# A change to a kernel

A Trainium2 kernel in Tile. Each change is traced through the code before it is run; then its result is given, and at the end why.

## The inputs

From the reference program:

~~~python
D_MODEL = 1024
BATCH = 1
SEQ = 256
DEPTH = 2
N_A = DEPTH // 2
N_B = DEPTH - N_A
N_META = 16
POOL_WINDOWS = (2, 4, 8, 16)
N_POOL_GROUPS = len(POOL_WINDOWS)
POOL_GROUP_DIM = D_MODEL // N_POOL_GROUPS
MAX_WINDOW = max(POOL_WINDOWS)
N_HEADS = 8
QK_NOPE_DIM = 128
QK_ROPE_DIM = 64
V_HEAD_DIM = 128
Q_LORA_RANK = 384
KV_LORA_RANK = 256
ROPE_THETA = 10000.0
ATTN_SCALE = (QK_NOPE_DIM + QK_ROPE_DIM) ** -0.5
Q_BLOCK = 128
N_EXPERT_GROUPS = 4
EXPERTS_PER_GROUP = 8
N_EXPERTS = N_EXPERT_GROUPS * EXPERTS_PER_GROUP
TOP_K_IN_GROUP = 2
D_EXPERT = 256
MOE_GROUP_ROWS = 256
RMS_EPS = 1e-6
NEG_INF = -1e30
D_FF = 2816
NORM_EPS = 1e-6
NSA_HEADS = 8
NSA_KV_HEADS = 2
NSA_GROUP = NSA_HEADS // NSA_KV_HEADS
NSA_HEAD_DIM = 64
CMP_BLOCK = 32
CMP_STRIDE = 16
SEL_BLOCK = 64
SEL_TOPK = 16
WINDOW = 512
FORCE_SCORE = 1e4
SSD_HEADS = 16
SSD_HEAD_DIM = 64
SSD_D_INNER = SSD_HEADS * SSD_HEAD_DIM
SSD_GROUPS = 2
SSD_STATE = 128
SSD_CONV = 4
SSD_CHUNK = 128
SSD_NORM_EPS = 1e-5
def setup_inputs(seed=0):
    out = dict(first_inputs(seed))
    for name, value in second_inputs(seed + 1).items():
        if name != "x":
            out[name + "_2"] = value
    return out
def setup_inputs(seed=0):
    import zlib
    import numpy as np
    out = dict(_drawn_inputs(seed))
    spreads = {}
    factors = {'b_q_norm': 3.362,
     'router_g_bias': 3.202,
     'a_cmp_pe_k_2': 191.128,
     'a_cmp_pe_v_2': 8.0,
     'c_w1_2': 8.0,
     'c_w2_2': 8.0,
     'c_ln_b_2': 5.739,
     'c_k_k_2': 7.438}
    for name, (base, spread) in spreads.items():
        noise = np.random.default_rng([zlib.crc32(name.encode()), seed]).standard_normal(out[name].shape)
        drawn = base * np.exp(spread * noise) if base else spread * noise
        out[name] = __import__('jax').numpy.asarray(drawn.astype(out[name].dtype))
    for name, factor in factors.items():
        out[name] = (out[name] * factor).astype(out[name].dtype)
    return out
~~~

## The kernel

This version passes the check below. Parts that the changes do not touch are left out, as marked.

~~~python
import math
from contextlib import ExitStack, contextmanager
import numpy as np
import concourse.bass as bass
import concourse.tile as tile
from concourse import mybir
F32 = mybir.dt.float32
R32 = mybir.dt.float32r
BF16 = mybir.dt.bfloat16
I32 = mybir.dt.int32
AF = mybir.ActivationFunctionType
OP = mybir.AluOpType
AX = mybir.AxisListType
PSUM = bass.MemoryType.PSUM
P = 128
D = 1024
S = 256
NM = 16
L = S + NM
KD = D // P
NE = 32
CAP = 32
NG = NE // 4
NF = 22
NEG = -1e30
def blocks(w):
# ... lines 27 to 32 stand in the diff
        out.append(np.ascontiguousarray(b[i:i + 16].transpose(1, 0, 2)).reshape(-1))
    return np.concatenate(out)
def pad_cols(w, n):
    return np.concatenate([w, np.zeros((w.shape[0], n - w.shape[1]), w.dtype)], 1)
def cols(v):
    v = np.asarray(v).reshape(-1)
    return v.reshape(-1, P).T
VECS1 = [("a_norm", 8), ("a_scale", 8), ("kv_norm", 8), ("kv_lat", 2), ("b_norm", 8), ("q_norm", 3),
         ("ffn0", 8), ("ffn1", 8)]
TAB = [("ident", 128), ("pcol", 8)]
# ... lines 43 to 49 stand in the diff
XT = 8
WINDOWS = (2, 4, 8, 16)
def offsets(spec):
    out, o = {}, 0
    for n, k in spec:
# ... lines 55 to 57 left out
def tables():
    i = np.arange(P)
    inv = 10000.0 ** (-np.arange(0, 64, 2, dtype=np.float32) / np.float32(64))
    ang = np.arange(L, dtype=np.float32)[:, None] * inv.astype(np.float32)[None, :]
# ... lines 62 to 66 left out
    t = {
        "ident": np.eye(P),
        "mask": np.where(np.arange(L)[None, :] - 144 <= i[:, None], 0.0, NEG),
# ... lines 70 to 74 left out
    t["cmask"] = ok.reshape(P, 32)
    t["cadd"] = np.where(ok, 0.0, NEG).reshape(P, 32)
    t["upto"] = i[:, None] <= i[None, :]
    t["after"] = i[:, None] > i[None, :]
    same = (i[:, None] // 64) == (i[None, :] // 64)
# ... lines 80 to 85 left out
    return {name: np.concatenate([t[n].astype(np.float32) for n, _ in tab], 1)
            for name, tab in (("tab", TAB), ("taba", TABA), ("tabm", TABM), ("tabr", TABR))}
def bands():
    s, t = np.arange(L)[:, None], np.arange(L)[None, :]
    out = []
    for o, n, m in ((0, P, 144), (P, P, 144), (2 * P, 16, 16)):
# ... lines 92 to 94 left out
        out.append(pad_rows(b.reshape(n, -1), P))
    out.append((np.arange(P)[:, None] < np.arange(P)[None, :]).astype(np.float32))
    return np.ascontiguousarray(np.concatenate(out, 1))
def fm(a):
    n, d = a.shape
    return np.ascontiguousarray(a.T.reshape(d // P, P, n).transpose(1, 0, 2))
def pack1(a):
# ... lines 102 to 105 left out
    v = [a["a_norm"][0], a["a_scale"][0], a["kv_norm"], a["kv_lat_norm"], a["b_norm"][0], a["b_q_norm"][0],
# ... lines 107 to 110 left out
    o["a_w"] = np.ascontiguousarray(a["a_w"][0].reshape(4, 2, P, 256).transpose(2, 0, 1, 3)).reshape(-1)
    r = np.concatenate([a["router_g"], a["router_e"]], 2)
    o["wr"] = np.ascontiguousarray(r.reshape(2, KD, P, 36).transpose(2, 0, 1, 3))
    o["br"] = np.concatenate([a["router_g_bias"], a["router_e_bias"]], 1)
    gu = np.concatenate([a["w_gate"], a["w_up"]], 3).reshape(2, NG, 4, 2, 4, P, 512)
# ... lines 116 to 125 stand in the diff
        o[f"w_o{g}"] = blocks(a["b_w_o"][0][512 * g:512 * g + 512])
    return o
VECS2 = [("final", 8)] + [(f"n{l}{i}", 8) for l in range(2) for i in range(6)] + [
    ("conv", 48), ("convb", 12), ("dskip", 8), ("ssdn", 8), ("mu", 48), ("w0", 8), ("a0", 8), ("kk", 8), ("ka", 8),
    ("rk", 8), ("lnb", 8)]
def ffn_gu(g, u):
    K, M = g.shape
    b = np.stack([w.reshape(K // P, P, M // P, P).transpose(2, 0, 1, 3) for w in (g, u)], 1)
    return tiles(b.reshape(-1, P, P))
def rows_major(w):
    K, M = w.shape
    return np.ascontiguousarray(w.reshape(-1, 2048 // M, P, M).transpose(0, 2, 1, 3)).reshape(-1)
def pad_rows(w, n):
    return np.concatenate([w, np.zeros((n - w.shape[0], w.shape[1]), w.dtype)], 0)
def pack2(a):
    o = {}
    for l in range(2):
        for f in (1, 2):
            o[f"gu{l}{f}"] = ffn_gu(a[f"ffn{f}_w_gate_2"][l], a[f"ffn{f}_w_up_2"][l])
            o[f"dn{l}{f}"] = blocks(a[f"ffn{f}_w_down_2"][l])
# ... lines 146 to 151 left out
    gd = pad_cols(np.concatenate([pad_cols(w[:, 1280:z0], 32), w[:, d0:]], 1), P)
# ... lines 153 to 155 left out
    o["w_in"] = blocks(np.concatenate([gd] + xz + [kv[0], kv[2], kv[4], kv[1], kv[3], kv[5], w[:, hq]], 1))
    wo = a["ab_w_out_2"][0]
    o["w_outs"] = blocks(wo[512:])
    o["w_outa"] = blocks(wo[hq])
    o["pw1"] = np.ascontiguousarray(np.stack([a[f"a_cmp_w1_{n}_2"][0].reshape(16, P, 64).transpose(1, 0, 2)
                                              for n in "kv"], 1)).reshape(-1)
    o["pw2"] = np.ascontiguousarray(np.stack([a[f"a_cmp_w2_{n}_2"][0] for n in "kv"], 1))
    o["ppe"] = np.ascontiguousarray(np.stack([a[f"a_cmp_pe_{n}_2"][0].reshape(16, P).T for n in "kv"], 1))
# ... lines 164 to 173 left out
    o["cw_k"] = blocks(a["c_w_k_2"][0])
    o["cw_r"] = rows_major(a["c_w_r_2"][0])
    o["cw_v"] = np.ascontiguousarray(a["c_w_v_2"][0].reshape(KD, P, 4, S).transpose(2, 1, 0, 3)).reshape(-1)
    wo = a["c_w_o_2"][0]
    o["cw_o0"], o["cw_o1"] = blocks(wo[:512]), blocks(wo[512:])
    o["cwa1"] = rows_major(np.concatenate([pad_cols(a[f"c_{n}1_2"][0], 128) for n in "wa"], 1))
    o["cg1"] = rows_major(pad_cols(a["c_g1_2"][0], 256))
    o["cwa2"] = np.concatenate([pad_rows(a[f"c_{n}2_2"][0], 128) for n in "wa"], 1).reshape(-1)
    o["cg2"] = blocks(pad_rows(a["c_g2_2"][0], 256))
# ... lines 183 to 185 left out
def setup(tc, st, I):
    c = Ctx()
    c.tc, c.nc, c.I = tc, tc.nc, I
    nc = c.nc
    c.cst = st.enter_context(tc.tile_pool(name="cst", bufs=1))
    c.ps = st.enter_context(tc.tile_pool(name="ps", bufs=1, space=PSUM))
# ... lines 192 to 195 left out
    c.eps6 = c.cst.tile([P, 1], F32, name="eps6")
    nc.vector.memset(c.eps6, 1e-6)
    c.t = {}
    c.places, c.place = [], 0
    c.halves, c.half = [], 0
# ... lines 201 to 209 left out
def wtile(c):
    c.place += 1
    p, tag = c.places[c.place % len(c.places)]
    return p.tile([P, 2048], F32, tag=tag, name="w")
def table(c, pool, name, spec):
    c.t.update(vecs(c, name, spec, pool))
def vecs(c, name, spec, pool):
    off, n = offsets(spec)
    t = pool.tile([P, n], F32, name=name)
    c.nc.sync.dma_start(t, c.I[name])
    return {k: t[:, o:o + w] for k, (o, w) in off.items()}
def bank(c):
    c.n += 1
    c.turn += 1
    i = c.rot[c.turn % len(c.rot)]
    return c.ps.tile([P, 512], F32, tag=f"ps{i}", name=f"p{c.n}")
@contextmanager
def kept(c, n):
    rot, out = c.rot, []
    for i in rot[-n:]:
# ... lines 230 to 232 left out
        out.append(f)
# ... lines 234 to 236 left out
def weave(source, most):
    live, now, n = [], 0.0, 0
    while True:
        while len(live) < most:
            g = source()
            if g is None:
                break
            live.append([now, n, g])
# ... lines 245 to 250 left out
        if y is None:
# ... lines 252 to 255 left out
def wload(c, name, i, n=2048):
    t = wtile(c)
    a = c.I[name]
    c.nc.sync.dma_start(t[:, :n], bass.AP(tensor=a.tensor, offset=a.offset + i * P * 2048, ap=[[n, P], [1, n]]))
    return t
@contextmanager
def halves(c, n):
    with c.tc.tile_pool(name=f"hl{c.n}", bufs=1, side="right") as p:
        old = c.halves
        c.halves = old + [(p, len(old) + i) for i in range(n)]
        yield
        c.halves = old
def split(c, w, o, n=1024, place=None):
    if place is None:
        c.half += 1
        place = c.half
    p, i = c.halves[place % len(c.halves)]
    h = p.tile([P, 1024], R32, tag=f"wh{i}", name="wh")
    l = p.tile([P, 1024], R32, tag=f"wl{i}", name="wl")
    c.last = [c.nc.scalar.activation(h[:, :n], w[:, o:o + n], AF.Copy),
              c.nc.vector.tensor_tensor(l[:, :n], w[:, o:o + n], h[:, :n], op=OP.subtract)]
    return h, l
def mm3(c, out, wh, wl, ah, al, start, stop):
    mm = c.nc.tensor.matmul
    mm(out, wh, ah, start=start, stop=False, skip_group_check=True)
# ... lines 281 to 288 stand in the diff
    def part(self, i, place=None):
# ... lines 290 to 296 stand in the diff
                if i >= n - more:
                    place = self.free + i - (n - more)
                elif i >= n - more - self.free:
                    place = i - (n - more - self.free)
            with ExitStack() as st:
                for b in self.behind:
                    st.enter_context(self.c.tc.issue_after(b.ins))
# ... lines 304 to 309 stand in the diff
        for i in range(n):
# ... lines 311 to 330 stand in the diff
    for m in range(M):
        p = bank(c)
        with ExitStack() as st:
            if then and m == M - 1:
                d.part((M * K - 1) // 8)
                then.ahead(AHEAD)
                for i in c.last:
                    st.enter_context(c.tc.issue_after(i.ins))
            d.col(m, p[:, :N], src)
            evac(m, p[:, :N])
        if late and m:
            late(m - 1)
        if fill:
            fill(m)
    if late:
        late(M - 1)
def toks(N):
    return [(t, t * P, min(P, N - t * P)) for t in range(-(-N // P))]
def rows_rstd(c, pool, xs, n, out):
    nc = c.nc
    s = pool.tile([P, 2], F32, name="ss", bufs=3)
    for i, x in enumerate(xs):
        junk = pool.tile([P, 1024], F32, name="junk")
        nc.scalar.activation(junk[:n, :x.shape[-1]], x, AF.Square, accum_out=s[:n, i:i + 1])
    if len(xs) > 1:
        nc.vector.tensor_tensor(s[:n, :1], s[:n, :1], s[:n, 1:], op=OP.add)
    nc.scalar.activation(out, s[:n, :1], AF.Sqrt, bias=c.eps6[:n], scale=1.0 / D)
    nc.vector.reciprocal(out, out)
def spread(c, pool, p, tk, dim, eps):
    nc = c.nc
    col = pool.tile([P, len(tk)], F32, name="col", bufs=2)
    for n in sorted({n for _, _, n in tk}):
        t = [i for i, _, w in tk if w == n]
# ... lines 364 to 370 left out
def rstd(c, pool, x, K, N, dim, eps, name="rs"):
    nc = c.nc
    tk = toks(N)
    p = bank(c)
    for k in range(K):
        sq = pool.tile([P, N], F32, name="sq" + name, bufs=2)
        nc.scalar.activation(sq, x(k), AF.Square)
        for t, o, n in tk:
            nc.tensor.matmul(p[:n, t:t + 1], sq[:, o:o + n], c.ones[:, :1], start=k == 0 and t == 0,
                             stop=k == K - 1, skip_group_check=True)
    r = pool.tile([P, N], F32, name=name)
    nc.scalar.activation(r, spread(c, pool, p, tk, dim, eps)[:, :N], AF.Copy)
    return r
class Squares:
    def __init__(self, c, pool, K, name="sum"):
        self.c, self.pool, self.K, self.name, self.k = c, pool, K, name, 0
# ... lines 387 to 409 stand in the diff
def parts(c, h, l, x, scale=None):
    nc = c.nc
    if scale is None:
        nc.scalar.activation(h, x, AF.Copy)
        nc.vector.tensor_tensor(l, x, h, op=OP.subtract)
    else:
        nc.scalar.activation(h, x, AF.Copy, scale=scale)
        nc.vector.scalar_tensor_tensor(l, x, scale, h, op0=OP.mult, op1=OP.subtract)
def pool_mixer(c, x, v):
    nc, tc = c.nc, c.tc
    tk = toks(L)
    with ExitStack() as st:
        st.enter_context(halves(c, 2))
        p = st.enter_context(tc.tile_pool(name="pm", bufs=1))
        w = wload(c, "a_w", 0)
        xt = p.tile([P, 3, D], F32, name="xt")
        for t, o, n in tk:
            nc.sync.dma_start(xt[:n, t], c.I["h0t"][o:o + n])
        band = p.tile([P, 4 * 304 + P], F32, name="band")
        nc.sync.dma_start(band, c.I["band"])
        nc.gpsimd.tensor_copy(c.bef, band[:, 4 * 304:])
        c.late()
        xh = p.tile([P, KD, L], R32, name="xh")
        xl = p.tile([P, KD, L], R32, name="xl")
        for k in range(KD):
            parts(c, xh[:, k], xl[:, k], x[:, k], v["a_norm"][:, k:k + 1])
        wp = [split(c, w, o) for o in (0, 1024)]
# ... lines 437 to 439 left out
        z = p.tile([P, 3, D], F32, name="z", bufs=2)
        for u in range(2):
            for t, o, n in tk:
                q = bank(c)
                for j in range(2):
                    g = 2 * u + j
                    for k in range(2):
                        a = slice(j * 512 + k * 256, j * 512 + k * 256 + 256)
                        mm3(c, q[:n, j * 256:j * 256 + 256], xh[:, 2 * g + k, o:o + n], xl[:, 2 * g + k, o:o + n],
# ... lines 449 to 453 left out
        for m in range(KD):
            q = bank(c)
            for t, o, n in tk:
                r = min(144, L - o)
                b = t * 576 + m // 2 * r
                nc.tensor.matmul(q[:, o:o + r], z[:n, t, m * P:m * P + P], band[:n, b:b + r], start=t == 0, stop=t == 2,
                                 skip_group_check=True)
            nc.vector.scalar_tensor_tensor(x[:, m], q[:, :L], v["a_scale"][:, m:m + 1], x[:, m], op0=OP.mult,
                                           op1=OP.add)
def first_of(c, p, out, cand, T, n):
# ... lines 464 to 468 left out
    nc.vector.tensor_reduce(m, k, axis=AX.X, op=OP.min)
    nc.vector.tensor_tensor(out, k, m[:, :, None].to_broadcast([P, T, n]), op=OP.is_equal)
def slots(c, q, tok, sl, rank, E1, E2):
    nc = c.nc
    T = len(tok)
    u = q.tile([P, T, NE], F32, name="su")
    w = q.tile([P, 2, T, NE], F32, name="sw")
    io = c.slot[:, None, :NE].to_broadcast([P, T, NE])
    nc.vector.tensor_scalar(u, rank, float(CAP), 16384.0, op0=OP.is_ge, op1=OP.mult)
    nc.vector.tensor_tensor(u, u, rank, op=OP.add)
    nc.vector.scalar_tensor_tensor(u, io, float(CAP), u, op0=OP.mult, op1=OP.add)
# ... lines 480 to 486 stand in the diff
    with ExitStack() as st:
        st.enter_context(ring(c, MORE[layer]))
        p = st.enter_context(tc.tile_pool(name="moe", bufs=1))
        br = c.br[:, layer]
        hh = p.tile([P, T, D], R32, name="hh")
        hl = p.tile([P, T, D], R32, name="hlo")
        rows = p.tile([P, 4, N], F32, name="rows")
# ... lines 494 to 498 left out
        with ExitStack() as s2:
            q = s2.enter_context(tc.tile_pool(name="route", bufs=1))
# ... lines 501 to 503 left out
            xt = q.tile([P, T, D], F32, name="xt")
# ... lines 505 to 507 left out
            for h in range(2):
# ... lines 509 to 512 left out
                for k in range(4 * h, 4 * h + 4):
                    for t, o, n in tok:
                        nc.tensor.matmul(pl[:n, t * 36:t * 36 + 36], x[:, k, o:o + n], c.wr[:, k],
                                         start=k == 0 and t == 0, stop=k == KD - 1, skip_group_check=True)
# ... lines 517 to 530 left out
            nc.vector.tensor_reduce(gm, g, axis=AX.X, op=OP.max)
# ... lines 532 to 544 left out
            for i, E in enumerate((E1, E2)):
                m = q.tile([P, T], F32, name=f"m{i}")
                nc.vector.tensor_reduce(m, em, axis=AX.X, op=OP.max)
# ... lines 548 to 551 left out
                mx.append(m)
# ... lines 553 to 576 left out
        def experts(lp):
            G = 256
            for gg in range(NG // 2):
                if gg:
                    nc.vector.tensor_scalar(sl[:, :2], sl[:, :2], -float(G), None, op0=OP.add)
                Sm = lp.tile([P, T, G], R32, name="Sm", bufs=2)
# ... lines 583 to 589 left out
                for k in range(KD):
                    xT.append(lp.tile([P, G], F32, name="xT", bufs=XT))
                    pg = bank(c)
                    for t, o, n in tok:
                        for i, hx in enumerate((hh, hl)):
                            nc.tensor.matmul(pg[:, :G], hx[:n, t, k * P:k * P + P], Sm[:n, t],
                                             start=t == 0 and i == 0, stop=t == T - 1 and i == 1)
                    gk = gain[:, k:k + 1]
# ... lines 598 to 603 left out
                for g in (2 * gg, 2 * gg + 1):
                    so = g % 2 * P
                    po = bank(c)
                    for hf in range(2):
                        ws = [moe_tile(c, layer, g, hf * 4 + j) for j in range(4)]
# ... lines 609 to 621 left out
                    ws = [moe_tile(c, layer, g, 8 + j) for j in range(4)]
                    y = [lp.tile([P, 512], F32, name="y", bufs=3) for _ in range(2)]
                    for nh in range(2):
                        py = bank(c)
                        for f in range(2):
                            for j in range(4):
                                nc.tensor.matmul(py[32 * j:32 * j + 32], hT[:, f, 32 * j:32 * j + 32],
                                                 ws[j][:, f * D + nh * 512:f * D + nh * 512 + 512], start=f == 0,
# ... lines 630 to 634 left out
                    sc = lp.tile([P, N], F32, name="sc", bufs=2)
                    s1 = lp.tile([P, N], F32, name="sc1")
                    pc = c.t["pcol"][:, g:g + 1]
                    for i, o in enumerate((s1, sc)):
                        nc.vector.scalar_tensor_tensor(o, rows[:, i], pc, rows[:, 2 + i], op0=OP.is_equal, op1=OP.mult)
                    nc.vector.tensor_tensor(sc, sc, s1, op=OP.add)
                    for k in range(KD):
                        pz = bank(c)
                        nc.tensor.matmul(pz[:, :N], y[k // 4][:, k % 4 * P:k % 4 * P + P], sc, start=True, stop=True)
                        nc.vector.tensor_tensor(x[:, k], x[:, k], pz[:, :N], op=OP.add)
# ... lines 645 to 647 left out
        for t, o, n in tok:
            nc.tensor.matmul(pcn[:, :NE], c.onb[:n], Eb[:n, t], start=t == 0, stop=t == T - 1)
        nc.vector.tensor_reduce(cnt[:, 0, :1], pcn[:, :NE], axis=AX.X, op=OP.max)
        nc.vector.tensor_scalar(cnt[:, 1, :8], c.slot[:, 1:9], float(CAP), cnt[:, 0, :1], op0=OP.mult, op1=OP.is_lt)
        nc.vector.tensor_reduce(cnt[:, 0, 1:2], cnt[:, 1, :8], axis=AX.X, op=OP.add)
# ... lines 653 to 658 stand in the diff
                beyond = lp.tile([P, T, NE], F32, name="beyond")
                nc.vector.tensor_scalar(rank, rank, -float(CAP), None, op0=OP.add)
                nc.vector.tensor_scalar(beyond, rank, 0.0, 65536.0, op0=OP.is_lt, op1=OP.mult)
                nc.vector.tensor_tensor(rank, rank, beyond, op=OP.add)
                slots(c, lp, tok, sl, rank, E1, E2)
            with tc.tile_pool(name="exq", bufs=1) as lp:
                experts(lp)
def moe_tile(c, layer, g, j):
    t = wtile(c)
    c.nc.sync.dma_start(t, c.I["moe"][layer, g, j])
    return t
def rope(c, p, out, raw, N, o, rows=P, name="rp"):
    nc = c.nc
    pr = bank(c)
    nc.tensor.matmul(pr[:rows, :N], c.t["rot"][:rows, :rows], raw[:rows], start=True, stop=True)
    t = p.tile([P, N], F32, name=name)
    nc.vector.tensor_tensor(t[:rows], pr[:rows, :N], c.t["sin"][:rows, o:o + N], op=OP.mult)
    nc.vector.tensor_tensor(out, raw[:rows], c.t["cos"][:rows, o:o + N], op=OP.mult)
    nc.vector.tensor_tensor(out, out, t[:rows], op=OP.add)
def softmax(c, p, s, ps, n, mask, scale):
    nc = c.nc
    nc.vector.scalar_tensor_tensor(s[:, :n], ps, scale, mask, op0=OP.mult, op1=OP.add)
    m = p.tile([P, 2], F32, name="smx", bufs=4)
    nc.vector.tensor_reduce(m[:, :1], s[:, :n], axis=AX.X, op=OP.max, negate=True)
# ... lines 683 to 694 stand in the diff
        kn = p.tile([P, H, L], F32, name="kn")
        kr = p.tile([P, L], F32, name="kr")
        vt = p.tile([P, 3, D], F32, name="vt")
        qr = p.tile([P, 4, S], F32, name="qr")
# ... lines 699 to 724 stand in the diff
            for k in range(2):
# ... lines 726 to 733 stand in the diff
                                               op1=OP.mult)
                parts(c, qh[:, k], ql[:, k], cq[:, k])
            dense(c, "w_uk", 2, H, L, lambda k: (lh[:, k], ll[:, k]),
                  lambda m, ps: nc.scalar.activation(kn[:, m], ps, AF.Copy))
            wf = wload(c, "w_uv", 0)
            hl = [split(c, wf, k * D) for k in range(2)]
            for t, o, n in toks(L):
                for nh in range(2):
                    pv = bank(c)
                    a = slice(nh * 512, nh * 512 + 512)
                    for k in range(2):
# ... lines 745 to 747 left out
                        else:
                            nc.tensor.matmul(pv[:n], lat[:, k, o:o + n], wf[:, k * D + nh * 512:k * D + nh * 512 + 512],
                                             start=k == 0, stop=k == 1)
                    nc.scalar.activation(vt[:n, t, nh * 512:nh * 512 + 512], pv[:n], AF.Copy)
        with tc.tile_pool(name="att", bufs=1) as q:
            oh = q.tile([P, H, S], R32, name="oh")
            ol = q.tile([P, H, S], R32, name="ol")
            qn = q.tile([P, H, S], F32, name="qn")
            have = {"q": 0, "o": 0}
            def queries():
                uq = Dense(c, "w_uq", 3, 12)
                src = lambda k: (qh[:, k], ql[:, k])
                late = None
                for m in range(12):
                    ps = bank(c)
                    uq.col(m, ps[:, :S], src)
# ... lines 764 to 766 left out
                    if m < 4:
                        t = q.tile([P, S], F32, name="qrr", bufs=2)
                        nc.scalar.activation(t, ps[:, :S], AF.Copy)
                        late = lambda m=m, t=t: rope(c, q, qr[:, m], t, S, NM, name="qrp")
# ... lines 771 to 774 left out
            def out(g):
                d = Dense(c, f"w_o{g}", 4, KD)
                for m in range(KD):
                    ps = bank(c)[:, :S]
                    d.col(m, ps, lambda k: (oh[:, 4 * g + k], ol[:, 4 * g + k]))
                    nc.vector.tensor_tensor(x[:, m, NM:], x[:, m, NM:], ps, op=OP.add)
                    yield 1.3, 0
            def head(hd):
# ... lines 783 to 786 left out
                for b in range(2):
                    n = NM + P + b * P
# ... lines 789 to 791 left out
                    nc.tensor.matmul(ps[:, :n], qr[rh, hd // 2, qs], kr[rh, :n], start=False, stop=True)
                    s = q.tile([P, L], F32, name="s", bufs=6)
                    softmax(c, q, s, ps[:, :n], n, c.t["mask"][:, L - n:], scale)
                    sc.append(s)
# ... lines 796 to 798 left out
                for b in range(2):
                    n = NM + P + b * P
# ... lines 801 to 807 left out
                    nc.vector.tensor_copy(pT[:NM, full, qs], pt[:NM, full * P:full * P + P])
# ... lines 809 to 813 left out
                nc.tensor.matmul(po[:, :P], vt[:NM, 1, vs], pT[:NM, 1, :P], start=False, stop=False)
                nc.tensor.matmul(po[:, P:S], vt[:, 1, vs], pT[:, 1, P:], start=False, stop=False)
                nc.tensor.matmul(po[:, P:S], vt[:NM, 2, vs], pT[:NM, 2, P:], start=False, stop=True)
                parts(c, oh[:, hd], ol[:, hd], po[:, :S])
# ... lines 818 to 829 left out
class Final:
    def __init__(self, c, x, gain):
        self.c, self.x, self.gain, self.stack = c, x, gain, ExitStack()
        p = self.stack.enter_context(c.tc.tile_pool(name="fin", bufs=1, side="right"))
        self.r = rstd(c, p, lambda k: x[:, k], KD, S, D, c.eps6)
    def chunk(self, k):
        pin(self.c, self.c.nc.vector.scalar_tensor_tensor(self.x[:, k], self.x[:, k], self.gain[:, k:k + 1], self.r,
# ... lines 837 to 839 left out
def router(c, layer, gain):
    c.nc.sync.dma_start(c.wr, c.I["wr"][:, layer])
    c.nc.gpsimd.tensor_tensor(c.wr, c.wr, gain[:, :, None].to_broadcast([P, KD, 36]), op=OP.mult)
def block1(c, upto=9):
    nc = c.nc
    with ExitStack() as st:
        st.enter_context(ring(c, 12 - BASE))
        p = st.enter_context(c.tc.tile_pool(name="b1", bufs=1))
        x = c.cst.tile([P, KD, L], F32, name="x")
        v = vecs(c, "vec1", VECS1, p)
        for k in range(0, KD, 2):
            nc.sync.dma_start(x[:, k:k + 2], c.I["h0"][:, k:k + 2])
# ... lines 852 to 856 left out
        c.slot = p.tile([P, 256], F32, name="slot")
        nc.gpsimd.iota(c.slot, pattern=[[1, 256]], base=0, channel_multiplier=0, allow_small_or_imprecise_dtypes=True)
        def late():
            table(c, c.cst, "tab", TAB)
            c.ident = c.t["ident"]
            router(c, 0, v["ffn0"])
            b = c.I["br"]
# ... lines 864 to 873 stand in the diff
def second(c, st):
    p = st.enter_context(c.tc.tile_pool(name="b2", bufs=1))
    v = vecs(c, "vec2", VECS2, p)
    st.enter_context(halves(c, AHEAD))
    return v
class Normed:
    def __init__(self, c, x, gain, coef):
        self.c, self.x, self.stack, self.r = c, x, ExitStack(), None
        nc = c.nc
        self.p = p = self.stack.enter_context(c.tc.tile_pool(name=f"nrm{c.n}", bufs=1, side="right"))
        self.g = p.tile([P, KD], F32, name="pg")
        nc.vector.tensor_scalar(self.g, gain, coef, None, op0=OP.mult)
        self.h = p.tile([P, KD, S], F32, name="h")
        self.sq = Squares(c, p, KD)
    def add(self, m, ps):
        nc = self.c.nc
        self.sq.add(ps)
        nc.vector.tensor_scalar(self.h[:, m], ps, self.g[:, m:m + 1], None, op0=OP.mult)
        if m == KD - 2:
            s = self.p.tile([P, 1], F32, name="pre")
            pin(self.c, nc.scalar.activation(s, self.c.eps6, AF.Sqrt))
    def chunk(self, k):
        nc, p, x = self.c.nc, self.p, self.x
        if self.r is None:
            self.r = self.sq.done(p)
# ... lines 899 to 903 left out
class Normal:
    def __init__(self, c, p, x, gain, prev, d):
        self.c, self.p, self.x = c, p, x
        self.h = p.tile([P, KD, S], R32, name="xh")
        self.l = p.tile([P, KD, S], R32, name="xl")
        self.sq = Squares(c, p, KD, "xs")
        low = None
        for k in range(KD):
            a = prev.chunk(k)
            g = gain[:, k:k + 1]
            h, l = self.h[:, k], self.l[:, k]
            i = pin(c, c.nc.scalar.activation(h, x[:, k], AF.Copy, scale=g))
            if low:
                j = low()
                if k == BEHIND:
                    d.behind = [i, j]
            low = lambda h=h, l=l, k=k, g=g: pin(c, c.nc.vector.scalar_tensor_tensor(l, x[:, k], g, h, op0=OP.mult,
                                                                                  op1=OP.subtract))
        low()
        with ExitStack() as st:
            for n in (a, i):
                if n is not None:
                    st.enter_context(c.tc.issue_after(n.ins))
            for k in range(KD):
                self.sq.add(x[:, k])
        prev.close()
    def __call__(self, k):
        return self.h[:, k], self.l[:, k]
    def rstd(self):
        r = self.p.tile([P, S], F32, name="rx")
        self.c.nc.scalar.activation(r, self.sq.done(self.p)[:, :S], AF.Copy)
        return r
def ffn(c, x, prev, d, wdn, gpre, gpost, then=None):
    nc, tc = c.nc, c.tc
    with ExitStack() as st:
        st.enter_context(ring(c, 6 - BASE))
        p = st.enter_context(tc.tile_pool(name="ffn", bufs=1))
        ah = p.tile([P, NF, S], R32, name="ah")
        al = p.tile([P, NF, S], R32, name="al")
        q = st.enter_context(tc.tile_pool(name="ffx", bufs=1))
        src = Normal(c, q, x, gpre, prev, d)
# ... lines 945 to 968 left out
def silu_half(c, p, out, xh, shape, name="th"):
    t = p.tile(shape, F32, name=name, bufs=2)
    c.nc.scalar.activation(t, xh, AF.Tanh)
    c.nc.vector.scalar_tensor_tensor(out, t, 1.0, xh, op0=OP.add, op1=OP.mult)
# ... lines 973 to 975 left out
def nsa_ssd(c, x, prev, v, d, then=None):
    nc, tc = c.nc, c.tc
    with ExitStack() as st:
# ... lines 979 to 996 left out
        with ExitStack() as s1:
            q = s1.enter_context(tc.tile_pool(name="win", bufs=1))
            src = Normal(c, q, x, v["n02"], prev, d)
# ... lines 1000 to 1002 left out
            w2 = q.tile([P, 2, 64], F32, name="w2")
# ... lines 1004 to 1013 left out
            def ev(kind, j, ps):
                r = R[0]
                if kind == "x":
                    xb = q.tile([P, 3 + S], F32, name="xb", bufs=2)
                    nc.gpsimd.memset(xb[:, :3], 0.0)
                    nc.vector.tensor_tensor(xb[:, 3:], ps, r, op=OP.mult)
                    y = q.tile([P, S], F32, name="cy", bufs=3)
                    nc.scalar.activation(y, xb[:, 3:], AF.Identity, scale=cw[:, 36 + j:37 + j], bias=cw[:, 48 + j:49 + j])
                    for u in range(3):
                        nc.vector.scalar_tensor_tensor(y, xb[:, u:u + S], cw[:, 12 * u + j:12 * u + j + 1], y,
                                                       op0=OP.mult, op1=OP.add)
                    silu_half(c, q, xc[:, j], y, [P, S])
                elif kind == "z":
                    y = q.tile([P, S], F32, name="cy", bufs=3)
                    nc.vector.scalar_tensor_tensor(y, ps, 0.5, r, op0=OP.mult, op1=OP.mult)
                    silu_half(c, q, zs[:, j], y, [P, S])
                else:
                    t = q.tile([P, S], F32, name="raw", bufs=3)
                    nc.vector.tensor_tensor(t, ps, r, op=OP.mult)
                    if kind == "gd":
                        return lambda: tokens(t, 48, gdt)
                    if kind == "q" or kind == "k" and j:
                        return lambda: rope(c, q, qf[:, j] if kind == "q" else kf[:, j - 1], t, S, 0)
                    if kind == "k":
                        kcv[0] = q.tile([P, S], F32, name="kc")
                        return lambda: rope(c, q, kcv[0], t, S, 0)
                    if j:
                        return lambda: tokens(t, P, vt[:, :, j - 1])
                    kcv[1] = q.tile([P, S], F32, name="vc")
                    nc.gpsimd.tensor_copy(kcv[1], t)
            def cols(a, b):
                late = None
                n = 0
                for m in range(a, b):
                    if m == 0:
                        two, one = bank(c), bank(c)
                        outs = [two[:, :S], two[:, S:], one[:, :S]]
# ... lines 1051 to 1114 left out
        with ExitStack() as s1:
# ... lines 1116 to 1118 left out
            part = q.tile([P, KD, S], F32, name="part")
# ... lines 1120 to 1127 left out
            def ev(m, ps):
                nc.vector.tensor_tensor(part[:, m], part[:, m], ps, op=OP.add)
                h.add(m, part[:, m])
            dense(c, "w_outa", 4, KD, S, lambda k: (mh[:, k], ml[:, k]), ev, then=then)
    return h
def nsa(c, q, qf, kf, vt, gdt, kcm, vcm, oh, ol):
# ... lines 1134 to 1223 left out
    def first():
        yield from compressed(0)
        yield from compressed(1)
        yield from heads(0)
        yield from heads(2)
# ... lines 1229 to 1237 left out
    nc.scalar.dma_start(rowv, bass.AP(tensor=d.tensor, offset=d.offset, ap=[[0, P], [16, 2], [1, 16]]))
# ... lines 1239 to 1257 left out
        nc.tensor.matmul(pc[:, k * H:k * H + H], c.t["upto"], da[:, k], start=True, stop=True)
# ... lines 1259 to 1261 left out
    nc.tensor.matmul(pc[:, :H], c.t["after"], da[:, 0], start=True, stop=True)
# ... lines 1263 to 1300 left out
                    nc.tensor.matmul(pr[:, j * P:j * P + P], da[:, k, h:h + 1].to_broadcast([P, P]), c.t["upto"],
                                     start=True, stop=True)
# ... lines 1303 to 1347 left out
def rwkv(c, x, prev, v, d, then=None):
    nc, tc = c.nc, c.tc
    NP = KD
    with ExitStack() as st:
        p = st.enter_context(tc.tile_pool(name="rw", bufs=1))
        KR = p.tile([P, NP, 4, 2, 64], F32, name="KR")
# ... lines 1354 to 1362 left out
        T = p.tile([P, 32, 32], F32, name="T32")
        def xs():
            return [[p.tile([P, S], R32, name="xs", tag=f"xs{i}", bufs=NP) for i in range(2)] for _ in range(NP)]
        table(c, p, "tabr", TABR)
        ps = bank(c)
# ... lines 1368 to 1381 left out
        with tc.tile_pool(name="rec", bufs=3) as q:
            part = rwkv_rec(c, p, q, v, xv, hg, KR, bb, kt, Vt, gg, bon, dc, inv, T, o, result)
        h = Normed(c, x, v["n13"], 1.0)
        def ev(m, ps):
            nc.vector.tensor_tensor(part[m], part[m], ps, op=OP.add)
            h.add(m, part[m])
# ... lines 1388 to 1390 left out
def rwkv_in(c, p, q, x, r, v, d, KR, bb, kt, ld, dc, inv, T, xs):
    nc = c.nc
    NP = KD
    four = lambda t: t.rearrange("p (c n) -> p c n", c=4)
    half = [slice(0, 64), slice(64, 128)]
# ... lines 1396 to 1402 left out
    nc.scalar.dma_start(w0, bass.AP(tensor=w0d.tensor, offset=w0d.offset, ap=[[0, P], [1, D]]))
# ... lines 1404 to 1426 left out
    sq = {}
    rn = q.tile([P, 2, NP, 2], F32, name="rn")
    with kept(c, 3) as keep:
        stat, low, lowg = [f() for f in keep]
        def ev(m, ps):
            nc.scalar.activation(kt[m], ps, AF.Copy)
            nc.scalar.activation(KR[:, m, :, 0], four(ps), AF.Copy, scale=v["kk"][:, m:m + 1])
            sq[m] = temp("ksq")
            nc.scalar.activation(sq[m], ps, AF.Square, scale=v["kk"][:, m:m + 1])
# ... lines 1436 to 1444 left out
        outs = [b2[:, :S], b2[:, S:], b1[:, :S]]
# ... lines 1446 to 1484 left out
        ps = bank(c)[:, :S]
        nc.tensor.matmul(ps, w2[:, D + m * P:D + m * P + P], ha, start=True, stop=True)
        t, r = temp("th"), temp("ka")
        nc.scalar.activation(t, ps, AF.Tanh, scale=0.5, bias=sc[:, m:m + 1])
# ... lines 1489 to 1514 left out
    at = inv[:, 0]
# ... lines 1516 to 1527 left out
    with kept(c, 4) as keep:
        pr = [f() for f in keep]
        outs = [pr[m // 2][:, m % 2 * S:m % 2 * S + S] for m in range(NP)]
# ... lines 1531 to 1572 left out
def rwkv_rec(c, p, q, v, xv, hg, KR, bb, kt, Vt, gg, bon, dc, inv, T, outs, result):
    nc = c.nc
    NP, NC = KD, 4
    four = lambda t: t.rearrange("p (c n) -> p c n", c=NC)
    half = [slice(0, 64), slice(64, 128)]
# ... lines 1578 to 1587 left out
    w2 = None
    part = []
    def values(i, t, wait):
        ps = room()
        ts = slice(t * P, t * P + P)
        for k in range(KD):
            a, b = d.part(2 * i + k // 4)
# ... lines 1595 to 1598 left out
        for u, s in enumerate(half):
            for g in range(2):
                nc.scalar.activation(Vt[half[1 - g], 2 * i:2 * i + 2, 2 * t + u],
                                     ps[s].rearrange("p (m g i) -> p g m i", m=2, g=2)[:, g], AF.Copy)
        have["v"] += t
    def bonus(n):
        ps = bank(c)
# ... lines 1606 to 1612 left out
        for u, s in enumerate(half):
            for g in range(2):
                nc.vector.tensor_copy(
                    bon[half[1 - g], 4 * n:4 * n + 4].rearrange("p m (t u) -> p u t m", u=2)[:, u],
                    ps[s, :16].rearrange("p (t m g) -> p g t m", t=2, m=4)[:, g])
    def gate(m):
        ps = room()
# ... lines 1620 to 1622 left out
    def outer(m, wait):
        ps = room()
        for k in range(4):
            mm3(c, ps, *e.block(m, k), *outs[k], k == 0, k == 3)
            if k % 2:
                yield 0.65, wait
        part.append(p.tile([P, S], F32, name="part", tag="xs0", bufs=NP))
        nc.scalar.activation(part[m], ps, AF.Copy)
    e = Dense(c, "cw_o0", 4, KD)
    def fill():
# ... lines 1633 to 1639 left out
        w2 = wload(c, "cg2", 0)
# ... lines 1641 to 1647 left out
        while not all(k in outs for k in range(4)):
# ... lines 1649 to 1652 left out
    def pair(m):
        while 2 * have["v"] <= m:
            yield 0, 0.5
        bk = q.tile([P, NC, 2, 64], F32, name="bk")
        W1 = q.tile([P, NC, 2, 2, 64], F32, name="W1")
        X = q.tile([P, NC, 2, 64], F32, name="X")
        for h, s, o in heads:
            nc.scalar.activation(bk[s, :, h], four(bb[m][s]), AF.Copy)
# ... lines 1661 to 1667 stand in the diff
            pg = bank(c)
            for j in range(NC):
                nc.tensor.matmul(pg[:, j * P:j * P + P], bk[s, j].rearrange("p i n -> p (i n)"),
                                 KR[s, m, j].rearrange("p e n -> p (e n)"), start=True, stop=True)
            pg = pg.rearrange("p (j e t) -> p j e t", j=NC, e=2)
            nc.vector.tensor_tensor(G[s], pg[s], sub(0)[s], op=OP.mult)
            last[:] = [nc.vector.tensor_tensor(W1[o, :, h], pg[o], sub(1)[o], op=OP.mult)]
# ... lines 1675 to 1686 left out
        for i in (1, 0):
            t = q.tile([P, NC, 2, 32], F32, name=f"D{i}", bufs=2)
            nc.gpsimd.tensor_tensor(t, inv[:, i, :, 4 * m:4 * m + 4].rearrange("p t c -> p c t")[:, :, None].to_broadcast([P, NC, 2, 32]),
                                    c.t["uind"][:, None, :, None].to_broadcast([P, NC, 2, 32]), op=OP.mult)
            D2.append(t.rearrange("p c u t -> p c (u t)"))
# ... lines 1692 to 1707 left out
        py = banks[m % 3]()
        SD = None
        for j in range(NC):
            pr = bank(c)
            for h, s, o in heads:
                nc.tensor.matmul(pr[s, :64], W1[:, j, h, 0], X[:, j, h], start=True, stop=True)
                nc.tensor.matmul(py[o, 64 * j:64 * j + 64], W1[:, j, h, 1], X[:, j, h], start=j == 0, stop=False,
                                 skip_group_check=True)
# ... lines 1716 to 1721 left out
            nc.vector.tensor_copy(X[half[0], j, 0], pu[half[0], :64])
            nc.scalar.activation(X[half[1], j, 1], pu[half[1], :64], AF.Copy)
            yield 0.2, 0.8
            if j < NC - 1:
                pz = bank(c)
                for h, s, o in heads:
                    nc.tensor.matmul(pz[s, :64], BK[:, h, j], X[:, j, h], start=True, stop=True)
                new = q.tile([P, 64], F32, name="SD")
                for h, s, o in heads:
                    ST = X[s, j + 1, h]
# ... lines 1732 to 1738 left out
            for h, s, o in heads:
                nc.tensor.matmul(py[o, 64 * j:64 * j + 64], G[s, j, 1], X[s, j, h], start=False, stop=True,
                                 skip_group_check=True)
# ... lines 1742 to 1778 left out
        py = yield from pair(m)
        now["pairs"] -= 1
        done.append(norm(m, py))
    last = []
# ... lines 1783 to 1847 left out
~~~

## The check

Each version is built for the chip and then run in the instruction-level simulator with its race detector on. The run must end, and the outputs must be finite and agree with the reference within bounds. A version can fail by a data race, a semaphore race, a deadlock, NaN or inf, wrong values, a read of memory that it has not written, or a refusal by the build. The simulator fills memory that was never written with NaN and refuses most reads of bytes that still belong to an earlier tile. Tile gives a tile its slot at its first write; tiles of one tag take their slots in the order in which the code first writes them, while other ready work may be reordered; a deadlock over slots is found when the kernel is built.

## Change 1, to the kernel above

~~~diff
--- before.py
+++ after.py
@@ -27,6 +27,9 @@
     K, M = w.shape
     b = w.reshape(K // P, P, M // P, P).transpose(2, 0, 1, 3).reshape(-1, P, P)
     return tiles(b)
+def row_blocks(w):
+    K, M = w.shape
+    return tiles(w.reshape(K // P, P, M // P, P).transpose(0, 2, 1, 3).reshape(-1, P, P))
 def tiles(b):
     out = []
     for i in range(0, len(b), 16):
@@ -43,7 +46,7 @@
 TABA = [("mask", L), ("cos", L), ("sin", L), ("rot", 128)]
 TABM = [("cmask", 32), ("cadd", 32), ("upto", 128), ("after", 128)]
 TABR = [("gm", 256), ("gq", 256), ("uind", 2), ("hind", 2)]
-MORE = (5, 6)
+MORE = (4, 6)
 AHEAD = 3
 BASE = 4
 BEHIND = 5
@@ -116,10 +119,10 @@
     gu = gu.transpose(0, 1, 3, 2, 5, 4, 6).reshape(2, NG, 8, P, 2048)
     dn = a["w_down"].reshape(2, NG, 4, 2, P, D).transpose(0, 1, 2, 4, 3, 5).reshape(2, NG, 4, P, 2048)
     o["moe"] = np.concatenate([gu, dn], 2)
-    o["w_dkv"] = blocks(pad_cols(a["w_dkv"], 384))
+    o["w_dkv"] = row_blocks(pad_cols(a["w_dkv"], 384))
     o["w_uk"] = blocks(a["w_uk"].reshape(256, 1024))
     o["w_uv"] = np.ascontiguousarray(a["w_uv"].reshape(2, P, 1024).transpose(1, 0, 2)).reshape(-1)
-    o["w_dq"] = blocks(a["b_w_dq"][0])
+    o["w_dq"] = row_blocks(a["b_w_dq"][0])
     uq = a["b_w_uq"][0]
     o["w_uq"] = blocks(np.concatenate([uq[:, :, P:].reshape(384, 512), uq[:, :, :P].reshape(384, 1024)], 1))
     for g in range(2):
@@ -281,8 +284,9 @@
     mm(out, wh, al, start=False, stop=False, skip_group_check=True)
     mm(out, wl, ah, start=False, stop=stop, skip_group_check=True)
 class Dense:
-    def __init__(self, c, name, K, M, free=None):
+    def __init__(self, c, name, K, M, free=None, rows=False):
         self.c, self.name, self.K, self.nb, self.free = c, name, K, K * M, free
+        self.rows = rows and M
         self.w = None
         self.p = {}
         self.behind = []
@@ -290,7 +294,7 @@
         if i not in self.p:
             if i and i - 1 not in self.p:
                 self.part(i - 1)
-            if i % 2 == 0:
+            if i % 2 == 0 or self.w is None:
                 self.w = wload(self.c, self.name, i // 2, min(16, self.nb - 8 * i) * P)
             if self.free and place is None:
                 n, more = -(-self.nb // 8), len(self.c.halves) - self.free
@@ -304,6 +308,10 @@
                 self.p[i] = split(self.c, self.w, i % 2 * 1024, min(8, self.nb - 8 * i) * P, place)
             self.behind = self.c.last
         return self.p[i]
+    def early(self):
+        c, t, a = self.c, wtile(self.c), self.c.I[self.name]
+        c.nc.sync.dma_start(t[:, :1024], bass.AP(tensor=a.tensor, offset=a.offset, ap=[[2048, P], [1, 1024]]))
+        self.p[0] = split(c, t, 0, place=0)
     def ahead(self, n):
         c, old = self.c, self.c.places
         c.places = old[:BASE]
@@ -311,20 +319,20 @@
             self.part(i, i)
         c.places = old
     def block(self, m, k):
-        b = m * self.K + k
+        b = k * self.rows + m if self.rows else m * self.K + k
         h, l = self.part(b // 8)
         o = b % 8 * P
         return h[:, o:o + P], l[:, o:o + P]
     def col(self, m, out, src):
         for k in range(self.K):
             mm3(self.c, out, *self.block(m, k), *src(k), k == 0, k == self.K - 1)
-    def first(self, outs, src):
+    def first(self, outs, src, two=2):
         mm = self.c.nc.tensor.matmul
         for k in range(self.K):
             h, l = src(k)
             for i in range(3):
                 for m, out in enumerate(outs):
-                    mm(out, self.block(m, k)[i == 1], l if i == 2 else h, start=k == 0 and i == 0 and m % 2 == 0,
+                    mm(out, self.block(m, k)[i == 1], l if i == 2 else h, start=k == 0 and i == 0 and m % two == 0,
                        stop=k == self.K - 1 and i == 2, skip_group_check=True)
 def dense(c, name, K, M, N, src, evac, late=None, fill=None, then=None):
     d = Dense(c, name, K, M, then and AHEAD)
@@ -387,23 +395,23 @@
     def add(self, x):
         c, nc = self.c, self.c.nc
         self.k += 1
-        if self.k in (1, self.K):
-            sq = self.pool.tile([P, S], F32, name=f"{self.name}{self.k}")
-            if self.k == 1:
-                self.acc = sq
+        if self.k == 1:
+            sq = self.pool.tile([P, S], F32, name=f"{self.name}1")
+            self.sums = [sq]
         else:
-            sq = self.pool.tile([P, S], F32, name=self.name, bufs=2)
+            sq = self.pool.tile([P, S], F32, name=self.name, bufs=3)
         nc.scalar.activation(sq, x, AF.Square)
-        if 1 < self.k < self.K:
-            nc.gpsimd.tensor_tensor(self.acc, self.acc, sq, op=OP.add)
-        self.last = sq
+        if 1 < self.k < self.K - 1:
+            nc.gpsimd.tensor_tensor(self.sums[0], self.sums[0], sq, op=OP.add)
+        elif self.k > 1:
+            self.sums.append(sq)
     def done(self, pool):
         c, nc = self.c, self.c.nc
         p = bank(c)
-        for i, sq in enumerate((self.acc, self.last)):
+        for i, sq in enumerate(self.sums):
             for t in range(2):
                 nc.tensor.matmul(p[:, t:t + 1], sq[:, t * P:t * P + P], c.ones[:, :1], start=i == 0 and t == 0,
-                                 stop=i == 1, skip_group_check=True)
+                                 stop=i == 2, skip_group_check=True)
         return spread(c, pool, p, toks(S), D, c.eps6)
 def pin(c, i):
     return c.tc.keep_in_program_order(i)
@@ -480,7 +488,7 @@
     for i, E in enumerate((E1, E2)):
         nc.vector.tensor_tensor(w[:, i], u, E, op=OP.mult)
     nc.vector.tensor_reduce(sl[:, :2], w, axis=AX.X, op=OP.add)
-def moe(c, x, N, layer, gain):
+def moe(c, x, N, layer, gain, then=None):
     nc, tc = c.nc, c.tc
     tok = toks(N)
     T = len(tok)
@@ -653,6 +661,8 @@
         nc.vector.tensor_copy(nr, cnt[:, 0, 1:2])
         with tc.tile_pool(name="exp", bufs=1) as lp:
             experts(lp)
+        if then:
+            then()
         more = nc.values_load(nr[:1, :1], min_val=0, max_val=8)
         with tc.For_i(0, more, 1):
             with tc.tile_pool(name="exs", bufs=1) as lp:
@@ -683,12 +693,12 @@
     nc.scalar.activation(s[:, :n], s[:, :n], AF.Exp, bias=m[:, :1], accum_out=m[:, 1:2])
     nc.vector.reciprocal(m[:, 1:2], m[:, 1:2])
     nc.gpsimd.tensor_scalar(s[:, :n], s[:, :n], m[:, 1:2], None, op0=OP.mult)
-def mla(c, x, v):
+def mla(c, x, v, d):
     nc, tc = c.nc, c.tc
     H = 8
     scale = 192.0 ** -0.5
     with ExitStack() as st:
-        st.enter_context(halves(c, 2))
+        st.enter_context(halves(c, 1))
         p = st.enter_context(tc.tile_pool(name="mla", bufs=1))
         table(c, p, "taba", TABA)
         router(c, 1, v["ffn1"])
@@ -699,26 +709,24 @@
         qh = p.tile([P, 3, S], R32, name="qh")
         ql = p.tile([P, 3, S], R32, name="ql")
         with tc.tile_pool(name="proj", bufs=1) as q:
-            xh = q.tile([P, KD, L], R32, tag="xh", name="xh")
-            xl = q.tile([P, KD, L], R32, tag="xl", name="xl")
-            for k in range(KD):
-                parts(c, xh[:, k], xl[:, k], x[:, k], v["kv_norm"][:, k:k + 1])
-            r = rstd(c, q, lambda k: x[:, k], KD, L, D, c.eps6)
+            def two(x, gain, n):
+                out = []
+                for k in range(KD):
+                    out.append([q.tile([P, L], R32, name=i, bufs=KD)[:, :n] for i in ("xh", "xl")])
+                    parts(c, *out[k], x[:, k], gain[:, k:k + 1])
+                return out
             lat = q.tile([P, 2, L], F32, name="lat")
             cq = q.tile([P, 3, S], F32, name="cq")
-            def ev(m, ps):
-                if m < 2:
-                    nc.vector.tensor_tensor(lat[:, m], ps, r, op=OP.mult)
-                else:
-                    t = q.tile([P, L], F32, name="krr")
-                    nc.vector.tensor_tensor(t[:64], ps[:64], r[:64], op=OP.mult)
-                    rope(c, q, kr[:64], t, L, 0, 64, name="krp")
-                    nc.scalar.dma_start(kr[64:], kr[:64])
-            dense(c, "w_dkv", KD, 3, L, lambda k: (xh[:, k], xl[:, k]), ev)
-            yh = q.tile([P, KD, L], R32, tag="xh", name="yh")
-            yl = q.tile([P, KD, L], R32, tag="xl", name="yl")
-            for k in range(KD):
-                parts(c, yh[:, k, :S], yl[:, k, :S], x[:, k, NM:], v["b_norm"][:, k:k + 1])
+            xs = two(x, v["kv_norm"], L)
+            c.half = 0
+            ps = [bank(c)[:, :L] for _ in range(3)]
+            d.first(ps, lambda k: xs[k], 1)
+            r = rstd(c, q, lambda k: x[:, k], KD, L, D, c.eps6)
+            ys = two(x[:, :, NM:], v["b_norm"], S)
+            for m in range(2):
+                nc.vector.tensor_tensor(lat[:, m], ps[m], r, op=OP.mult)
+            t = q.tile([P, L], F32, name="krr")
+            nc.vector.tensor_tensor(t[:64], ps[2][:64], r[:64], op=OP.mult)
             r2 = rstd(c, q, lambda k: lat[:, k], 2, L, 256, c.eps6, name="r2")
             lh = q.tile([P, 2, L], R32, name="lh")
             ll = q.tile([P, 2, L], R32, name="ll")
@@ -726,8 +734,14 @@
                 nc.vector.scalar_tensor_tensor(lat[:, k], lat[:, k], v["kv_lat"][:, k:k + 1], r2, op0=OP.mult,
                                                op1=OP.mult)
                 parts(c, lh[:, k], ll[:, k], lat[:, k])
-            dense(c, "w_dq", KD, 3, S, lambda k: (yh[:, k, :S], yl[:, k, :S]),
-                  lambda m, ps: nc.vector.tensor_tensor(cq[:, m], ps, r[:, NM:], op=OP.mult))
+            d = Dense(c, "w_dq", KD, 3, rows=True)
+            b = bank(c)
+            ps = [b[:, :S], b[:, S:], bank(c)[:, :S]]
+            d.first(ps, lambda k: ys[k])
+            rope(c, q, kr[:64], t, L, 0, 64, name="krp")
+            nc.scalar.dma_start(kr[64:], kr[:64])
+            for m in range(3):
+                nc.vector.tensor_tensor(cq[:, m], ps[m], r[:, NM:], op=OP.mult)
             r3 = rstd(c, q, lambda k: cq[:, k], 3, S, 384, c.eps6, name="r3")
             for k in range(3):
                 nc.vector.scalar_tensor_tensor(cq[:, k], cq[:, k], v["q_norm"][:, k:k + 1], r3, op0=OP.mult,
@@ -864,10 +878,12 @@
             nc.sync.dma_start(c.br, bass.AP(tensor=b.tensor, offset=b.offset, ap=[[0, P], [36, 2], [1, 36]]))
         c.late = late
         pool_mixer(c, x, v)
-        if upto > 1:
-            moe(c, x, L, 0, v["ffn0"])
-        if upto > 2:
-            mla(c, x, v)
+        with halves(c, 1):
+            d = Dense(c, "w_dkv", KD, 3, rows=True)
+            if upto > 1:
+                moe(c, x, L, 0, v["ffn0"], d.early)
+            if upto > 2:
+                mla(c, x, v, d)
         if upto > 3:
             moe(c, x[:, :, NM:], S, 1, v["ffn1"])
     return x
@@ -1661,7 +1677,7 @@
             nc.vector.tensor_copy(bk[s, :, 1 - h], four(kt[m][s]))
             nc.vector.tensor_copy(X[o, :, h], Vt[o, m])
             nc.scalar.activation(W1[s, :, h], KR[s, m], AF.Copy)
-            nc.gpsimd.memset(X[s, 0, h], 0.0)
+            nc.vector.memset(X[s, 0, h], 0.0)
         yield 0, 1.5
         G = q.tile([P, NC, 2, 64], F32, name="G")
         for h, s, o in heads:
~~~

### Trace

1. The hunks in order.
 - `row_blocks` is new: block index is k*(M/128)+m instead of m*K+k.
 - `MORE[0]` goes from 5 to 4.
 - `w_dkv` and `w_dq` are packed with `row_blocks`.
 - `Dense` gains `rows`, a reload when `self.w is None`, `early`, a new `block` index, and `two` in `first`.
 - `Squares` keeps three addends; tag `sum` goes to bufs=3; `stop=i == 2`.
 - `moe` calls `then()` after `experts`, before `values_load` and `For_i`.
 - `mla` takes `d`, opens `halves(c, 1)` inside another `halves(c, 1)`, uses per-k tiles of the tags `xh`/`xl` with bufs=8, holds three PSUM banks, and moves `rope`.
 - `block1` wraps `moe` and `mla` in `halves(c, 1)`.
 - `pair` moves a memset from gpsimd to vector.

2. Packing. `w.reshape(K//P, P, M//P, P).transpose(0, 2, 1, 3)` gives [k, m, p, col]; flattened, block k*3+m. `block` computes `k * self.rows + m` with `self.rows = rows and M` = 3. For k=0, m=2: b=2; k=7, m=2: b=23. nb = 24, so parts 0, 1, 2. The indices agree. Both users of the two weights pass `rows=True`.

3. `wload` of parts. Part 0 is blocks 0–7, part 1 blocks 8–15, both from the first 16-block tile; part 2 from `wload(i // 2 = 1, min(16, 24-16)*128 = 1024)`, offset P*2048, row step n=1024. `tiles` lays each group of up to 16 blocks as [P, count*128], so the second has row pitch 1024. `early` reads `ap=[[2048, P], [1, 1024]]` at offset 0: the first half of each 2048 row, blocks 0–7. Correct. `split(c, t, 0, place=0)` reads only `w[:, 0:1024]`, all written.

4. Part 1 after `early`: `self.w` is None, i=1, so the new test loads i//2=0 with min(16, 24-8)=16 blocks, 2048 columns. Then `split(..., 1024, min(8, 16)*128=1024)`. Correct blocks 8–15. In the other order, part 0 present, part 2 has i%2==0 and loads anew. For other `Dense` objects part 0 sets `self.w`, so the new test changes nothing. With `ahead(n)` parts also pass through `part`, which sets `self.w`.

5. Half slots in `mla`. `block1`'s `halves(c,1)` gives list [(p,0)] if `c.halves` was empty; `mla`'s adds (p', 1), so length 2, tags `wh0`, `wh1` in two pools. The pool name is `f"hl{c.n}"`; `c.n` counts banks, so the nested names differ because banks were taken in `moe`. `early` uses place=0: slot 0. `mla` sets `c.half = 0`; part 1 gets `c.half`=1, slot 1; part 2 gets 2, slot 0. Does part 2 wait for part 0 reads that cannot come first? In `first`, k=2: m=0,1 use blocks 6,7 (part 0), m=2 uses block 8 (part 1). But the loop is i over 3 and m inside: i=0 m=2 touches block 8, then i=1 m=0 needs block 6, part 0 again, still in slot 0. k=5: m=0 block 15 (part 1), m=1 block 16 (part 2). Part 2 overwrites slot 0; part 0 last read at k=2. i=1, m=0 at k=5 uses part 1, slot 1, still alive. No part is read after replacement, so order holds.

6. `w_dq`: a new `Dense`, `part(0)` has `c.half`=3, slot 1; part 1 slot 0; part 2 slot 1. The same crossings hold: part 0 ends at k=2 while part 2 starts at k=5. `w_uk` follows with K=2, M=8, 16 blocks, two parts in column order. `w_uv`: `split` of two halves takes two slots, held together; list length 2. The inner halves are the same count as before.

7. Can the `early` tile cross the dynamic loop? `then()` runs before `For_i`; the slot-0 half is held across the loop, read in `mla`. The loop body `experts` uses `moe_tile` through `wtile`, whose tag may be the one `early` used; that tile's reads (the two `split` operations) precede the loop in program order. Inside the loop `split` must not be called; the printed lines of `experts` use raw `ws` tiles with plain matmul and no `split`, apart from omitted lines. `early`'s pool is opened on side "right" outside `moe`, and `Dense` of layer 0 holds only tiles there. `wtile` places: `ring(c, MORE[0])` is open at that point, so the weight tile may sit in the ring's pool; its readers come before the ring closes, and the data used later is in `wh0`/`wl0`. Closed.

8. Does anything between use slot 0? `pool_mixer`'s `halves(c, 2)` closes before. `moe` on layer 0 prints no `split`. The last `moe` is outside the `with`. The `c.halves` restore in `halves` sets `old`, properly nested.

9. PSUM in `mla`. Three banks `ps = [bank(c)[:, :L] for _ in range(3)]`, L=272 fp32 = 1088 bytes, one bank each. `first(..., 1)`: m % 1 == 0 always, so every output starts with its own flag at k=0, i=0, as separate banks require. Next banks: `rstd` for r takes one plus those in `spread`; these are rotated by `c.turn`, without `kept`. The rotation has up to eight tags. Are the three read before their tags come round? ps[0], ps[1] are read after `r` and ps[2] at `t`, before r2. Between: `rstd` one bank, and `spread` (partly omitted) one. Were a tag reached again first, a tile would be written before an earlier one was read, with the read later in program order: a slot wait against program order. If `c.rot` has 8 entries, the fourth to eighth are free, five banks. `spread` loops over distinct n: toks(272) gives 128, 128, 16, then transposes; a single `rstd` at L taking more than five banks is not shown. The passing code's `rstd` uses one `bank` plus `spread`'s output.

10. `w_dq` outputs: `b[:, :S], b[:, S:]`, one bank of 512, plus another. `two=2`: m=0 start, m=1 not start, m=2 start. The Trainium skill's PSUM page says a `first_mm` clears the bits of the whole bank on the quadrants written, so m=1's first write finds clear bits and overwrites; m=0's matmul is issued earlier. Sound. `rope` then takes one bank, and ps is read before r3's `rstd`. Two live banks plus one: fine. `t` ("krr", bufs 1) is live from before r2 to `rope`, one allocation only.

11. `two()` tiles. Each call allocates per k `xh`, `xl` tiles with bufs=8; default tag is the name. Second call reuses slot k; the first readers, `d.first`, precede in program order. Shape [P, L] for both, sliced to S. `x[:, :, NM:]` then `x[:, k]` is [P, 256]. `parts(c, *out[k], x[:, k], gain[:, k:k+1])` matches. Could the list-comprehension variable `name=i` break? Both passes use the same names. Bytes are equal to before: 8×272×4×2.

12. `rstd` default names: the first `r` uses tag "sqrs", r2 "sqr2" at N=L, r3 at S, unchanged. `kr[64:]` DMA follows `rope`, which writes `kr[:64]`; both precede the heads.

13. `Squares`: K=8. k=1 → sums=[sq1]; k=2..6 gpsimd adds; k=7 and 8 append. `self.k < K-1` = 7 so 2..6. sums length 3, `stop=i == 2` matches. Tag `sum` bufs=3: tiles k=2..8; k=7 and 8 are retained with no later allocation, and k=8 needs at most the slot of k=5, whose reader was the gpsimd add. Removed names `sum8` have no other printed use. Space: before, 1+2+1 = 4 tiles; now 1+3 = 4. Equal.

14. Space in layer 0 `moe`. The outer `halves(c,1)` adds two [P,1024] fp32 = 8192 bytes per partition; MORE[0] drops one [P,2048] = 8192 bytes. Equal. In `mla`: 1+1 against 2, equal. `wtile` with four ring tiles: `ws` holds 4 at a time and BASE adds more.

15. `pair` memset: `nc.vector.memset(X[s, 0, h], 0.0)` writes an SBUF F32 tile, legal for VectorE; same bytes, reader `X[:, j, h]` at j=0. The vector copy beside it writes `X[o, :, h]`, the opposite half for the same h, so no overlap.

16. The low-precision check: `first` uses R32 operands in both, as `mm3` did. ps[2] rows 64–127 come from padded zero columns, and only `[:64]` is read.

17. Weighing. No fault follows from the printed lines. The riskiest new access is the part-0 half read in `mla` after the dynamic loop; `place=0` with `c.half = 0` and the part-2 overwrite at k=5 after the last part-0 read at k=2 close it. What stays open is the omitted bank rotation in `spread` and the loop's handling of a live half. The forecast is a pass.

Verdict before the run: it passes the check (chance of passing: 81 in 100).

### Result

The version passed the check.

## Why change 1 passed

A near version deadlocked:

~~~text
DeadlockException: Deadlock detected!
Tile w_2033 (needed by I-1777, BassTileLoopBlock from kernel.py::663) is waiting for a slot of tag 'w2' of pool 'ring0' (bufs=1); all of that tag's slots are held by w_1757.
If the tiles on a line above must be live at the same time, raise bufs= for their tag or give some of them another tag.
  line 1853, in kernel: with tile.TileContext(nc) as tc:
~~~

From that version to this one:

~~~diff
--- before.py
+++ after.py
@@ -295,5 +295,5 @@
             if i and i - 1 not in self.p:
                 self.part(i - 1)
-            if i % 2 == 0:
+            if i % 2 == 0 or self.w is None:
                 self.w = wload(self.c, self.name, i // 2, min(16, self.nb - 8 * i) * P)
             if self.free and place is None:
@@ -309,4 +309,8 @@
             self.behind = self.c.last
         return self.p[i]
+    def early(self):
+        c, t, a = self.c, wtile(self.c), self.c.I[self.name]
+        c.nc.sync.dma_start(t[:, :1024], bass.AP(tensor=a.tensor, offset=a.offset, ap=[[2048, P], [1, 1024]]))
+        self.p[0] = split(c, t, 0, place=0)
     def ahead(self, n):
         c, old = self.c, self.c.places
@@ -878,5 +882,5 @@
             d = Dense(c, "w_dkv", KD, 3, rows=True)
             if upto > 1:
-                moe(c, x, L, 0, v["ffn0"], lambda: d.part(0, 0))
+                moe(c, x, L, 0, v["ffn0"], d.early)
             if upto > 2:
                 mla(c, x, v, d)
~~~

The weak place is the tile that feeds part 0 of `w_dkv`. It comes from `wtile`, is filled before `tc.For_i(0, more, 1)`, and may share a tag with tiles that the loop's `experts` takes through `moe_tile`.

In the near version `d.part(0, 0)` called `wload` for min(16, 24) = 16 blocks, 2048 columns, and kept the tile as `self.w`. Part 0 read columns 0 to 1023 before the loop. Part 1, reached in `mla` after the loop, read columns 1024 to 2047 of the same tile. Its slot could not be freed until that later read, while the loop needed the slot to run.

The message fits: `w_2033`, needed by the `BassTileLoopBlock`, waits for tag 'w2' of 'ring0' (bufs=1), held by `w_1757`. That `w_1757` is this weight tile is likely; the message gives only its name.

`early` loads 1024 columns into a local `t` whose only reader is `split(c, t, 0, place=0)`, before the loop. `self.w` stays None, so `if i % 2 == 0 or self.w is None` makes part 1 load a new tile in `mla`. Only the split halves, in their own `halves` pool, cross the loop.

The rule behind the message is that a slot stays held until its tile's last use, read or write, is done.

On a chip. No chip run of this version is shown, and a pass in the simulator leaves that open.

The trace in hindsight. The forecast was right. Step 7 decided it: the `early` tile's only readers, the two `split` operations, precede the loop. Step 4 supplies the other half, the reload of 16 blocks for part 1 because `self.w` is None. Step 17 ranked the half kept across the loop as riskiest, while the near run broke on the weight tile's slot; step 7 had covered both.

The last sentence of step 6 holds only for the total: the `halves` that `mla` itself opens went from 2 to 1, and 1 + 1 equals the former 2, as step 14 counts. Recounted: part 0's last read is at k=2 (blocks 6 and 7), part 2 starts at k=5 (block 16), and the outer halves' 8192 bytes equal the dropped ring tile.

Step 9 rested on left-out lines of `spread` and the unprinted length of `c.rot`; step 14's ring count rested on the unprinted `ring`. The pass settles both doubts for the simulator.

To carry over. When a weight load is moved ahead of a dynamic loop that draws on the same tile tags, list every reader of the loaded tile, including a second half read through a cached reference, and check that the last one precedes the loop.
